# A change to a kernel

A Trainium2 kernel in Tile for eight cores. Each change is traced through the code before it is run; then its result is given, and at the end why.

## The inputs

From the reference program:

~~~python
D_MODEL = 1024
BATCH = 1
SEQ = 512
DEPTH = 2
HEAD_DIM = 64
ATT_HEADS = 6
CONV_GROUPS = 4
RWKV_HEADS = 6
ATT_W = ATT_HEADS * HEAD_DIM
CONV_W = CONV_GROUPS * HEAD_DIM
RWKV_W = RWKV_HEADS * HEAD_DIM
D_MIX = ATT_W + CONV_W + RWKV_W
DIFF_HALF = HEAD_DIM // 2
CONV_K = 3
DECAY_LORA = 64
ICLR_LORA = 64
GATE_LORA = 128
RWKV_SPLITS = (RWKV_W, RWKV_W, RWKV_W, DECAY_LORA, ICLR_LORA, GATE_LORA)
RWKV_COLS = 3 * RWKV_W + DECAY_LORA + ICLR_LORA + GATE_LORA
N_IN = 3 * ATT_W + 3 * CONV_W + RWKV_COLS
D_FF = 4 * D_MODEL
Q_BLOCK = 128
NORM_EPS = 1e-6
GN_EPS = 64e-5
kernel_name = 'hymba_diffattn_shortconv_rwkv7'
_drawn_inputs = setup_float32
def setup_float32(seed: int = 0) -> dict:
    key = jax.random.key(0)
    ks = iter(jax.random.split(key, 32))
    f32 = jnp.float32
    nrm = lambda shape, scale: jax.random.normal(next(ks), shape, f32) * scale
    uni = lambda shape: jax.random.uniform(next(ks), shape, f32)
    L = DEPTH
    return {
        'x': nrm((BATCH, SEQ, D_MODEL), 1.0),
        'norm_mix_g': 1.0 + nrm((L, D_MODEL), 0.02),
        'w_in': nrm((L, D_MODEL, N_IN), D_MODEL ** -0.5),
        'lam_q1': nrm((L, DIFF_HALF), 0.1),
        'lam_k1': nrm((L, DIFF_HALF), 0.1),
        'lam_q2': nrm((L, DIFF_HALF), 0.1),
        'lam_k2': nrm((L, DIFF_HALF), 0.1),
        'subln_g': 1.0 + nrm((L, HEAD_DIM), 0.02),
        'conv_w': nrm((L, CONV_K, CONV_W), CONV_K ** -0.5),
        'shift_mu': uni((L, RWKV_COLS)),
        'rwkv_w0': -6.0 + 5.0 * uni((L, RWKV_W)),
        'rwkv_w_up': nrm((L, DECAY_LORA, RWKV_W), 0.1 * DECAY_LORA ** -0.5),
        'rwkv_a0': nrm((L, RWKV_W), 0.1),
        'rwkv_a_up': nrm((L, ICLR_LORA, RWKV_W), 0.5 * ICLR_LORA ** -0.5),
        'rwkv_g_up': nrm((L, GATE_LORA, RWKV_W), GATE_LORA ** -0.5),
        'rwkv_k_k': 0.85 + nrm((L, RWKV_W), 0.02),
        'rwkv_k_a': 1.0 + nrm((L, RWKV_W), 0.02),
        'rwkv_r_k': nrm((L, RWKV_HEADS, HEAD_DIM), 0.1),
        'lnx_g': 1.0 + nrm((L, RWKV_W), 0.02),
        'lnx_b': nrm((L, RWKV_W), 0.02),
        'w_out': nrm((L, D_MIX, D_MODEL), D_MIX ** -0.5),
        'norm_mlp_g': 1.0 + nrm((L, D_MODEL), 0.02),
        'w_mlp_up': nrm((L, D_MODEL, D_FF), D_MODEL ** -0.5),
        'w_mlp_down': nrm((L, D_FF, D_MODEL), D_FF ** -0.5),
        'final_norm_g': 1.0 + nrm((D_MODEL,), 0.02),
    }
def setup_float32(seed=0):
    import zlib
    import numpy as np
    out = dict(_drawn_inputs(seed))
    spreads = {}
    factors = {'lam_q1': 4.0,
     'subln_g': 4.887,
     'rwkv_w_up': 8.0,
     'rwkv_a0': 3.852,
     'rwkv_k_k': 5.642,
     'rwkv_k_a': 6.025,
     'lnx_g': 8.0,
     'lnx_b': 7.828,
     'final_norm_g': 2.87}
    for name, (base, spread) in spreads.items():
        noise = np.random.default_rng([zlib.crc32(name.encode()), seed]).standard_normal(out[name].shape)
        drawn = base * np.exp(spread * noise) if base else spread * noise
        out[name] = __import__('jax').numpy.asarray(drawn.astype(out[name].dtype))
    for name, factor in factors.items():
        out[name] = (out[name] * factor).astype(out[name].dtype)
    return out
def setup_inputs():
    return {k: jnp.asarray(v).astype(jnp.bfloat16) for k, v in setup_float32(0).items()}
~~~

## The kernel

This version passes the check below.

~~~python
import math
import numpy as np
import ml_dtypes
from concourse import bass, mybir
BF = mybir.dt.bfloat16
F32 = mybir.dt.float32
AF = mybir.ActivationFunctionType
OP = mybir.AluOpType
X = mybir.AxisListType.X
L = 2
T = 512
D = 1024
NK = 8
C1 = -math.exp(-0.5) * 0.5
EPS = 1e-6
GN_EPS = 64e-5
NEG = -1.0e30
GROUPS = [list(range(8))]
SET_B = "natural_log_exp_and_others"
SET_A = "exp_and_others"
def input_shard_spec():
    return {
        "w_mlp_up": (None, None, ("core_a", "core_b", "hbm")),
        "w_mlp_down": (None, ("core_a", "core_b", "hbm"), None),
    }
def _consts():
    i = np.arange(128)
    same = (i[:, None] // 64) == (i[None, :] // 64)
    eye = np.eye(128)
    cols = {}
    parts = []
    def put(name, a):
        cols[name] = (sum(p.shape[1] for p in parts), a.shape[1])
        parts.append(np.asarray(a, np.float32))
    r = i % 64
    c64 = np.arange(64)
    strict_u = (r[:, None] < c64[None, :]).astype(np.float32)
    incl_u = (r[:, None] <= c64[None, :]).astype(np.float32)
    strict_l = (r[:, None] > c64[None, :]).astype(np.float32)
    blk = lambda n: ((r[:, None] // n) == (c64[None, :] // n)).astype(np.float32)
    put("ident", eye)
    put("onesbd", same)
    put("center", eye - same / 64.0)
    put("ones", np.ones((128, 128)))
    put("reset", np.broadcast_to((np.arange(256) % 64 != 0), (128, 256)))
    put("id64", (r[:, None] == c64[None, :]))
    put("m4", np.concatenate([-strict_u * blk(4), -strict_l * blk(4)], 1))
    put("mPBQ", np.concatenate([incl_u, -strict_u, incl_u], 1))
    put("mN", -strict_l)
    put("z16", blk(16) - blk(4))
    put("z64", 1.0 - blk(16))
    put("causal", np.where(i[:, None] >= i[None, :], 0.0, NEG))
    return cols, np.concatenate(parts, 1).astype(ml_dtypes.bfloat16)
def kernel(tc, ins, outs):
    nc = tc.nc
    V, S, G, PE = nc.vector, nc.scalar, nc.gpsimd, nc.tensor
    out = outs[0]
    w_in, w_out = ins["w_in"], ins["w_out"]
    cc_cols, cc_np = _consts()
    const_dram = nc.inline_tensor(cc_np, name="ctab")
    pid = nc.partition_id()
    hd = pid % 6
    with (
        tc.sbuf_pool(name="const", bufs=1) as cp,
        tc.sbuf_pool(name="wts", bufs=1) as wp,
        tc.sbuf_pool(name="act", bufs=1) as ap,
        tc.sbuf_pool(name="work", bufs=1) as kp,
        tc.sbuf_pool(name="work2", bufs=2) as k2,
        tc.psum_pool(name="ps", bufs=4) as pp,
        tc.psum_pool(name="pq", bufs=3) as pq,
        tc.psum_pool(name="po", bufs=1) as po,
    ):
        def ps(shape, dt=F32):
            return pp.tile(shape, dt, name="ps", tag="ps")
        def psq(shape, dt=F32):
            return pq.tile(shape, dt, name="psq", tag="psq")
        NOSYNC = mybir.DependencyInfo(mybir.DependencyClass.NoSync, mybir.DependencyReason.DATA)
        def after(later, earlier):
            tc.add_manual_dep(later.ins, earlier.ins.name, NOSYNC, reason="act table order")
        tabs = {"cur": None, "tail": []}
        def table(name):
            t = S.preload_act_table_set(name)
            for e in tabs["tail"]:
                after(t, e)
            tabs["cur"], tabs["tail"] = t, []
            return t
        def act(*a, **k):
            ins_ = S.activation(*a, **k)
            after(ins_, tabs["cur"])
            tabs["tail"].append(ins_)
            return ins_
        xt = [ap.tile([128, D], BF, name=f"xt{t}") for t in range(4)]
        for t in range(4):
            nc.sync.dma_start(out=xt[t][:], in_=ins["x"][0, t * 128:(t + 1) * 128, :])
        cta = cp.tile([128, 384], BF, name="cta")
        ctb = cp.tile([128, cc_np.shape[1] - 384], BF, name="ctb")
        nc.scalar.dma_start(out=cta[:], in_=const_dram[:, 0:384])
        def con(name):
            o, n = cc_cols[name]
            return cta[:, o:o + n] if o < 384 else ctb[:, o - 384:o - 384 + n]
        class Params:
            def __init__(self, nm, n):
                self.t = cp.tile([n, 128], BF, name="prow" + nm)
                self.n, self.nm, self.row = 0, nm, {}
            def rows(self, name, n):
                self.row[name] = self.n
                self.n += n
                return self.t[self.row[name]:self.n, :]
            def dup(self, name, src):
                r = self.rows(name, L)
                G.dma_start(out=r.rearrange("l (d c) -> l d c", d=2), in_=src.unsqueeze(1).broadcast_to([L, 2, 64]))
            def finish(self):
                n = self.n
                p = ps([128, 128], BF)
                PE.transpose(p[:, 0:n], self.t[0:n, :], con("ident")[0:n, 0:n])
                self.p = cp.tile([128, n], F32, name="prm" + self.nm)
                V.tensor_copy(self.p[:], p[:, 0:n])
            def derive(self, nm, mul, add):
                o = cp.tile([128, self.n], F32, name=nm + self.nm)
                V.tensor_scalar(o[:], self.p[:], mul, add, op0=OP.mult, op1=OP.add)
                return o
        hT = [[ap.tile([128, 2, T + 2], BF, name=f"hT{i}_{l}") for i in range(4)] for l in range(L)]
        for l in range(L):
            for i in range(4):
                G.memset(hT[l][i][:, :, 0:2], 0.0)
        PG, PA, PB = Params("g", 16), Params("a", 18), Params("b", 44)
        mu = ins["shift_mu"]
        G.dma_start(out=PG.rows("gmix", 16), in_=ins["norm_mix_g"].rearrange("l (k p) -> (l k) p", p=128))
        G.dma_start(out=PA.rows("mu_lora", L), in_=mu[:, 1152:1280])
        for j, nm in enumerate(("mu_r", "mu_k", "mu_v")):
            PA.dup(nm, mu[:, bass.ds(hd * 64 + 384 * j, 64)])
        for nm in ("k_k", "w0", "a0", "k_a"):
            PA.dup(nm, ins["rwkv_" + nm][:, bass.ds(hd * 64, 64)])
        PA.dup("r_k", ins["rwkv_r_k"].rearrange("l h d -> l (h d)")[:, bass.ds(hd * 64, 64)])
        G.dma_start(out=PB.rows("mu_g", L), in_=mu[:, 1280:1408])
        for nm in ("lnx_g", "lnx_b"):
            PB.dup(nm, ins[nm][:, bass.ds(hd * 64, 64)])
        PB.dup("subln", ins["subln_g"][:, :])
        G.dma_start(out=PB.rows("conv", 12), in_=ins["conv_w"].rearrange("l j (c p) -> (l j c) p", p=128))
        G.dma_start(out=PB.rows("gmlp", 16), in_=ins["norm_mlp_g"].rearrange("l (k p) -> (l k) p", p=128))
        G.dma_start(out=PB.rows("gfin", 8), in_=ins["final_norm_g"].rearrange("(k p) -> k p", p=128))
        lamt = cp.tile([128, 4, L, 32], BF, name="lamt")
        A0, R0 = 0, 1920
        SP = nc.sync
        def load_a(l):
            w = {}
            wv = w_in[l].rearrange("(k p) n -> p k n", p=128)
            w["in"] = wp.tile([128, NK, 512], BF, name=f"w_in{l}", tag="w_in")
            SP.dma_start(out=w["in"][:, :, 192:320], in_=wv[:, :, R0 + 1152:R0 + 1280])
            for dst, src in ((0, R0 + 384), (64, R0), (128, R0 + 768)):
                SP.dma_start(out=w["in"][:, :, dst:dst + 64], in_=wv[:, :, bass.ds(hd * 64 + src, 64)])
            w["lup"] = wp.tile([128, 64], BF, name=f"lup{l}")
            SP.dma_start(out=w["lup"][0:64, :], in_=ins["rwkv_w_up"][l][:, bass.ds(hd * 64, 64)])
            SP.dma_start(out=w["lup"][64:128, :], in_=ins["rwkv_a_up"][l][:, bass.ds(hd * 64, 64)])
            if l == 0:
                for j, nm in enumerate(("lam_q1", "lam_k1", "lam_q2", "lam_k2")):
                    SP.dma_start(out=lamt[:, j].rearrange("p l d -> p (l d)"),
                                 in_=ins[nm].rearrange("l d -> (l d)").partition_broadcast(128))
                SP.dma_start(out=ctb[:], in_=const_dram[:, 384:])
            for dst, src in ((320, A0), (384, A0 + 384), (448, A0 + 768)):
                SP.dma_start(out=w["in"][:, :, dst:dst + 64], in_=wv[:, :, bass.ds(hd * 64 + src, 64)])
            w["gup"] = wp.tile([128, 384], BF, name=f"gup{l}")
            SP.dma_start(out=w["gup"][:], in_=ins["rwkv_g_up"][l])
            w["cg"] = wp.tile([128, NK, 896], BF, name=f"w_cg{l}", tag="w_cg")
            SP.dma_start(out=w["cg"][:, :, 0:768], in_=wv[:, :, 1152:1920])
            SP.dma_start(out=w["cg"][:, :, 768:896], in_=wv[:, :, R0 + 1280:R0 + 1408])
            return w
        def load_b(l, w, gate=None):
            w["out"] = wp.tile([128, 8, D], BF, name=f"w_out{l}", tag="w_out")
            w["up"] = wp.tile([128, NK, 512], BF, name=f"w_up{l}", tag="w_up")
            w["down"] = wp.tile([128, 4, D], BF, name=f"w_down{l}", tag="w_down")
            if gate is not None:
                for lo, hi, c in ((0, 64, 0), (64, 128, 0), (0, 128, 6)):
                    G.tensor_copy(w["out"][lo:hi, c, 0:1], gate[lo:hi, 0:1])
                G.tensor_copy(w["up"][:, 0, 0:1], gate[:, 0:1])
                G.tensor_copy(w["down"][:, 0, 0:1], gate[:, 0:1])
            SP.dma_start(out=w["out"][0:64, 0:6, :], in_=w_out[l][0:384, :].rearrange("(h c) n -> c h n", c=64))
            SP.dma_start(out=w["out"][64:128, 0:6, :], in_=w_out[l][640:1024, :].rearrange("(h c) n -> c h n", c=64))
            SP.dma_start(out=w["out"][:, 6:8, :], in_=w_out[l][384:640, :].rearrange("(h c) n -> c h n", c=128))
            SP.dma_start(out=w["up"][:], in_=ins["w_mlp_up"][l].rearrange("(k p) n -> p k n", p=128))
            SP.dma_start(out=w["down"][:], in_=ins["w_mlp_down"][l].rearrange("(k p) n -> p k n", p=128))
        w = load_a(0)
        xo = ap.tile([64, D], BF, name="xo")
        nc.sync.dma_start(out=xo[:], in_=ins["x"][0][bass.ds(pid * 64, 64), :])
        load_b(0, w)
        biases = cp.tile([128, 3], F32, name="biases")
        V.memset(biases[:, 0:1], EPS)
        V.memset(biases[:, 1:2], GN_EPS)
        V.memset(biases[:, 2:3], 10.0 * math.log(2.0))
        b_eps, b_gn, b_kk = biases[:, 0:1], biases[:, 1:2], biases[:, 2:3]
        ident, onesbd = con("ident"), con("onesbd")
        table(SET_B)
        ssq = kp.tile([128, 2, 4], F32, name="ssq")
        junk = [ap.tile([128, 512], BF, name="junk", tag=f"junk{i}") for i in range(2)]
        warm = ps([128, 512])
        for t in range(4):
            for _ in range((3, 2, 2, 3)[t]):
                PE.matmul(warm[:], lhsT=xt[t][:, 0:128], rhs=xt[t][:, 0:512], start=True, stop=True)
            S.activation(junk[0][:], xt[t][:, 0:512], AF.Square, accum_out=ssq[:, 0, t:t + 1])
            V.scalar_tensor_tensor(junk[1][:], xt[t][:, 512:1024], 1.0, xt[t][:, 512:1024], op0=OP.mult, op1=OP.mult,
                                   accum_out=ssq[:, 1, t:t + 1])
        V.tensor_add(ssq[:, 0], ssq[:, 0], ssq[:, 1])
        rs0 = kp.tile([128, 4], F32, name="rs0")
        act(rs0[:], ssq[:, 0], AF.Ln, scale=1.0 / D, bias=b_eps)
        act(rs0[:], rs0[:], AF.Exp, scale=-0.5)
        dg = [kp.tile([128, 128], BF, name=f"dg{t}") for t in range(4)]
        for t in range(4):
            V.tensor_scalar(dg[t][:], ident, rs0[:, t:t + 1], 0.0, op0=OP.mult, op1=OP.add)
        PG.finish()
        for k in range(NK):
            p = ps([128, T])
            for t in range(4):
                PE.matmul(p[:, t * 128:(t + 1) * 128], lhsT=xt[t][:, k * 128:(k + 1) * 128], rhs=dg[t][:],
                          start=True, stop=True)
            gk = PG.p[:, k:k + 1]
            if k % 2:
                S.activation(hT[0][k // 2][:, k % 2, 2:T + 2], p[:], AF.Copy, scale=gk)
            else:
                V.tensor_scalar(hT[0][k // 2][:, k % 2, 2:T + 2], p[:], gk, 0.0, op0=OP.mult, op1=OP.add)
        PA.finish()
        omu = {"a": PA.derive("omu", -1.0, 1.0)}
        hpr = PA.derive("hpr", 0.5, 0.0)
        omh = PA.derive("omh", -0.5, 1.0)
        def par(name, i, t=None):
            P = next(q for q in (PG, PA, PB) if name in q.row)
            c = P.row[name] + i
            return (P.p if t is None else t)[:, c:c + 1]
        def par_omu(name, i):
            return par(name, i, omu["a" if name in PA.row else "b"])
        def gcols(gname, l):
            P = next(q for q in (PG, PA, PB) if gname in q.row)
            c = P.row[gname] + l * NK
            return P.p[:, c:c + NK].unsqueeze(2).broadcast_to([128, NK, 64])
        def inv_rms(x_res, power):
            sq = kp.tile([128, NK, 64], BF, name="sq")
            sp = psq([128, 64])
            for i in range(4):
                S.activation(sq[:, 2 * i:2 * i + 2], x_res[:, 2 * i:2 * i + 2], AF.Square)
                for k in range(2 * i, 2 * i + 2):
                    PE.matmul(sp[:], lhsT=con("ones"), rhs=sq[:, k, :], start=k == 0, stop=k == NK - 1)
            r = kp.tile([128, 64], F32, name="rstd")
            act(r[:], sp[:], AF.Ln, scale=1.0 / D, bias=b_eps)
            act(r[:], r[:], AF.Exp, scale=power)
            return r, sq
        def norm_to(x_res, gname, l, dst):
            xg = kp.tile([128, NK, 64], F32, name="xg")
            for i in range(4):
                V.tensor_mul(xg[:, 2 * i:2 * i + 2], x_res[:, 2 * i:2 * i + 2], gcols(gname, l)[:, 2 * i:2 * i + 2])
            r, sq = inv_rms(x_res, -0.5)
            n = NK // len(dst)
            for i in range(len(dst)):
                V.tensor_mul(dst[i][:], xg[:, n * i:n * i + n], r[:].unsqueeze(1).broadcast_to([128, n, 64]))
            return sq
        def keep_warm(rhs, n):
            p = ps([128, rhs.shape[-1]])
            for _ in range(n):
                PE.matmul(p[:], lhsT=con("ones"), rhs=rhs, start=True, stop=True)
        def allgather(dst, src, view, repeat="R p k t -> S p k (R t)"):
            with tc.collective(replica_groups=GROUPS, shared_outs=[d[:] for d in dst], sems=len(dst)) as c:
                for i in range(len(dst)):
                    inc = c.remote_dma_broadcast_einops(view(dst[i]), src[i][:], remote_sem=c.sems[i],
                                                        repeat=repeat)
                    c.wait_inc(c.sems[i], inc, acquire=[dst[i][:]])
        for l in range(L):
            h = hT[l]
            if l > 0:
                hn = [kp.tile([128, 2, 64], BF, name=f"hn{i}") for i in range(4)]
                sq = norm_to(res, "gmix", l, hn)
                keep_warm(sq[:].rearrange("p k t -> p (k t)"), 10)
                allgather(h, hn, lambda d: d[:, :, 2:T + 2])
            table(SET_A)
            def hk(k, c0, n):
                return h[k // 2][:, k % 2, c0:c0 + n]
            def mixed(p, nm, dst, dve=False):
                tmp = k2.tile([128, 256], F32, name="mixtmp")
                if dve:
                    V.tensor_scalar(tmp[:], p[:, 0:256], par(nm, l), 0.0, op0=OP.mult, op1=OP.add)
                else:
                    S.activation(tmp[:], p[:, 0:256], AF.Copy, scale=par(nm, l))
                V.scalar_tensor_tensor(dst, p[:, 1:257], par_omu(nm, l), tmp[:], op0=OP.mult, op1=OP.add)
            projs = []
            def proj_fold(c0):
                p = ps([128, 257])
                for k in range(NK):
                    for hf in range(2):
                        projs.append(PE.matmul(p[hf * 64:hf * 64 + 64, :], lhsT=w["in"][:, k, c0:c0 + 64],
                                               rhs=hk(k, 1 + 256 * hf, 257), start=k == 0, stop=k == NK - 1))
                return p
            zk = kp.tile([128, 256], BF, name="zk")
            zr = kp.tile([128, 256], BF, name="zr")
            zv = kp.tile([128, 256], BF, name="zv")
            zl = kp.tile([128, 512], BF, name="zl")
            th = kp.tile([64, 512], BF, name="th")
            lps = [ps([128, 257]) for _ in range(2)]
            for k in range(NK):
                for hf in range(2):
                    PE.matmul(lps[hf][:], lhsT=w["in"][:, k, 192:320], rhs=hk(k, 1 + 256 * hf, 257),
                              start=k == 0, stop=k == NK - 1)
            for hf in range(2):
                mixed(lps[hf], "mu_lora", zl[:, hf * 256:hf * 256 + 256])
                act(th[:, hf * 256:hf * 256 + 256], zl[0:64, hf * 256:hf * 256 + 256], AF.Tanh)
            pk = proj_fold(0)
            mixed(pk, "mu_k", zk[:], dve=True)
            zkk = kp.tile([128, 256], BF, name="zkk")
            V.tensor_scalar(zkk[:], zk[:], par("k_k", l), 0.0, op0=OP.mult, op1=OP.add)
            sqk = kp.tile([128, 256], BF, name="sqk")
            V.tensor_mul(sqk[:], zkk[:], zkk[:])
            wps, aps = ps([128, 256]), ps([128, 256])
            for hf in range(2):
                PE.matmul(wps[hf * 64:hf * 64 + 64, :], lhsT=w["lup"][0:64, :], rhs=th[:, hf * 256:hf * 256 + 256],
                          start=True, stop=True)
            for hf in range(2):
                PE.matmul(aps[hf * 64:hf * 64 + 64, :], lhsT=w["lup"][64:128, :],
                          rhs=zl[64:128, hf * 256:hf * 256 + 256], start=True, stop=True)
            tw = kp.tile([128, 256], F32, name="tw")
            tw_i = act(tw[:], wps[:], AF.Tanh, scale=0.5, bias=par("w0", l, hpr))
            ta = kp.tile([128, 256], BF, name="ta")
            after(act(ta[:], aps[:], AF.Tanh, scale=0.5, bias=par("a0", l, hpr)), tw_i)
            table(SET_B)
            ssp = ps([128, 256])
            PE.matmul(ssp[:], lhsT=onesbd, rhs=sqk[:], start=True, stop=True)
            ssm = kp.tile([128, 256], F32, name="ssm")
            V.tensor_scalar_max(ssm[:], ssp[:], 1e-24)
            act(ssm[:], ssm[:], AF.Ln, scale=float(2 ** 20))
            nkk = kp.tile([128, 256], BF, name="nkk")
            nkk_i = act(nkk[:], ssm[:], AF.Exp, scale=-0.5, bias=b_kk)
            pr, pv = proj_fold(64), proj_fold(128)
            ho = [kp.tile([128, 2, 66], BF, name=f"ho{i}") for i in range(4)]
            for i in range(4):
                G.tensor_copy(ho[i][:], h[i][:, :, bass.ds(pid * 64, 66)])
            qkp = psq([128, T])
            for k in range(NK):
                after(PE.matmul(qkp[:], lhsT=w["in"][:, k, 320:448], rhs=hk(k, 2, T), start=k == 0, stop=k == NK - 1), projs[2 * NK - 1])
            vp = psq([128, 4, 64])
            for t in range(4):
                for k in range(NK):
                    after(PE.matmul(vp[:, t, :], lhsT=hk(k, 2 + t * 128, 128), rhs=w["in"][:, k, 448:512],
                                    start=k == 0, stop=k == NK - 1), projs[2 * NK - 1])
            cgp = psq([128, 7, 66])
            def conv_proj(*ms):
                for m in ms:
                    for k in range(NK):
                        PE.matmul(cgp[:, m, :], lhsT=w["cg"][:, k, m * 128:m * 128 + 128], rhs=ho[k // 2][:, k % 2, :],
                                  start=k == 0, stop=k == NK - 1)
            tw1 = kp.tile([128, 256], F32, name="tw1")
            V.tensor_scalar(tw1[:], tw[:], 1.0, 0.0, op0=OP.add, op1=OP.add)
            cs = kp.tile([128, 256], F32, name="cs")
            V.tensor_tensor_scan(cs[:], con("reset"), tw1[:], 0.0, op0=OP.mult, op1=OP.add)
            din = kp.tile([128, 4, 66], BF, name="din")
            G.memset(din[:, :, 0:2], 1.0)
            cs4 = cs[:].rearrange("p (c t) -> p c t", c=4)
            dinv = kp.tile([128, 256], BF, name="dinv")
            dinv_i = act(dinv[:], cs[:], AF.Exp, scale=-C1)
            after(dinv_i, nkk_i)
            after(act(din[:, :, 2:66], cs4, AF.Exp, scale=C1), dinv_i)
            dc = kp.tile([128, 4], F32, name="dc")
            act(dc[:], cs4[:, :, 63], AF.Exp, scale=C1)
            av = kp.tile([128, 256], BF, name="av")
            V.tensor_scalar(av[:], ta[:], 0.5, 0.5, op0=OP.mult, op1=OP.add)
            kkn = kp.tile([128, 256], BF, name="kkn")
            V.tensor_mul(kkn[:], zkk[:], nkk[:])
            bt = kp.tile([128, 256], BF, name="bt")
            V.tensor_mul(bt[:], kkn[:], av[:])
            be = kp.tile([128, 256], BF, name="be")
            V.tensor_mul(be[:], bt[:], dinv[:])
            kr = kp.tile([128, 3, 4, 64], BF, name="kr")
            G.tensor_copy(kr[:, 2], con("id64").unsqueeze(1).broadcast_to([128, 4, 64]))
            V.tensor_mul(kr[:, 0], kkn[:].rearrange("p (c t) -> p c t", c=4), din[:, :, 1:65])
            n4x = kp.tile([128, 2, 2, 2, 64], BF, name="n4x")
            nn_ = kp.tile([128, 2, 2, 64], BF, name="nn_")
            pbq = kp.tile([128, 3, 2, 2, 64], BF, name="pbq")
            pns = []
            for hf in range(2):
                hs = slice(hf * 64, hf * 64 + 64)
                pn = ps([128, 2, 2, 64])
                for j in range(2):
                    for q in range(2):
                        c4, qs = j * 2 + q, slice(q * 64, q * 64 + 64)
                        ts = slice(c4 * 64, c4 * 64 + 64)
                        PE.matmul(pn[qs, 0, j, :], lhsT=be[hs, ts], rhs=kr[hs, 0, c4, :], start=True, stop=True)
                        PE.matmul(pn[qs, 1, j, :], lhsT=kr[hs, 0, c4, :], rhs=be[hs, ts], start=True, stop=True)
                V.tensor_mul(n4x[:, :, :, hf, :], pn[:], con("m4").rearrange("p (a c) -> p a c", a=2).unsqueeze(2)
                             .broadcast_to([128, 2, 2, 64]))
                pns.append(pn)
            conv_proj(0, 1)
            for hf in range(2):
                V.tensor_mul(nn_[:, :, hf, :], pns[hf][:, 1], con("mN").unsqueeze(1).broadcast_to([128, 2, 64]))
            km = kp.tile([128, 256], BF, name="km")
            V.tensor_scalar(km[:], ta[:], par("k_a", l, hpr), par("k_a", l, omh), op0=OP.mult, op1=OP.add)
            kd = kp.tile([128, 256], BF, name="kd")
            V.tensor_mul(kd[:], zk[:], km[:])
            kh = kp.tile([128, 256], BF, name="kh")
            V.tensor_mul(kh[:], kd[:], dinv[:])
            mixed(pr, "mu_r", zr[:])
            V.tensor_mul(kr[:, 1], zr[:].rearrange("p (c t) -> p c t", c=4), din[:, :, 2:66])
            mixed(pv, "mu_v", zv[:])
            for hf in range(2):
                hs = slice(hf * 64, hf * 64 + 64)
                pa = ps([128, 3, 2, 64])
                for j in range(2):
                    for q in range(2):
                        c4, qs = j * 2 + q, slice(q * 64, q * 64 + 64)
                        ts = slice(c4 * 64, c4 * 64 + 64)
                        PE.matmul(pa[qs, 0, j, :], lhsT=be[hs, ts], rhs=kr[hs, 1, c4, :], start=True, stop=True)
                        PE.matmul(pa[qs, 1:3, j, :], lhsT=kh[hs, ts], rhs=kr[hs, 0:2, c4, :], start=True, stop=True)
                V.tensor_mul(pbq[:, :, :, hf, :], pa[:], con("mPBQ").rearrange("p (a c) -> p a c", a=3).unsqueeze(2)
                             .broadcast_to([128, 3, 2, 64]))
            if l > 0:
                load_b(l, w, kh)
            conv_proj(2)
            def g4(m):
                return m.unsqueeze(1).broadcast_to([128, 4, 64])
            pT, bT, qT_ = (pbq[:, i].rearrange("p j h c -> p (j h) c") for i in range(3))
            nN = nn_[:].rearrange("p j h c -> p (j h) c")
            n4t, n4 = (n4x[:, i].rearrange("p j h c -> p (j h) c") for i in range(2))
            def quad(nm, *lead):
                return kp.tile([128, *lead, 4, 64], BF, name=nm)
            def qmm(o, g0, *pairs):
                for i in range(2):
                    for n, (lhsT, rhs) in enumerate(pairs):
                        for q in range(2):
                            qs = slice(q * 64, q * 64 + 64)
                            PE.matmul(o[qs, i], lhsT=ident[qs, qs] if lhsT is None else lhsT[qs, g0 + i, :],
                                      rhs=rhs[qs, g0 + i], start=n == 0, stop=n == len(pairs) - 1, skip_group_check=True)
            def evac(hh, dst, src):
                (V.tensor_copy if hh else S.copy)(dst, src)
            n4p = quad("n4p", 2)
            V.tensor_add(n4p[:].rearrange("p a g c -> p (a g) c"), n4x[:].rearrange("p a j h c -> p (a j h) c"),
                         con("id64").unsqueeze(1).broadcast_to([128, 8, 64]))
            z16, z64 = quad("z16"), quad("z64")
            G.tensor_mul(z16[:], nN, g4(con("z16")))
            z64_i = G.tensor_mul(z64[:], nN, g4(con("z64")))
            tkp = ps([128, 3, 2, 128], BF)
            for i, src in ((0, None), (1, be), (2, kh)):
                for j in range(2):
                    in_ = kr[:, 0, 2 * j:2 * j + 2, :].rearrange("p c t -> p (c t)") if i == 0 else src[:, j * 128:j * 128 + 128]
                    PE.transpose(tkp[:, i, j, :], in_, ident)
            rr = kp.tile([128, 4, 128], BF, name="rr")
            S.activation(rr[:, :, 0:64], tkp[:, 0].rearrange("p j (h c) -> p (j h) c", h=2), AF.Copy, scale=-1.0)
            bkt = kp.tile([128, 2, 4, 64], BF, name="bkt")
            S.copy(bkt[:].rearrange("p a g c -> p (a g c)"), tkp[:, 1:3].rearrange("p a j c -> p (a j c)"))
            vtp = ps([128, 2, 128])
            for j in range(2):
                PE.matmul(vtp[:, j, :], lhsT=zv[:, j * 128:j * 128 + 128], rhs=con("center"), start=True, stop=True)
            vt = quad("vt")
            S.copy(vt[:], vtp[:].rearrange("p j (h c) -> p (j h) c", h=2))
            sqt, x4, mm_, mp2 = quad("sqt"), quad("x4", 2), quad("mm_", 2), quad("mp2", 2)
            x16t, m6, m6s = quad("x16t"), quad("m6", 2), quad("m6s")
            r0, r1, wu = (kp.tile([128, 4, 128], BF, name=nm) for nm in ("r0", "r1", "wu"))
            HH = [(hh, 2 * hh, slice(2 * hh, 2 * hh + 2)) for hh in range(2)]
            for hh, g0, gs in HH:
                p = ps([128, 2, 64])
                qmm(p, g0, (n4, n4t))
                S.copy(sqt[:, gs], p[:])
            for hh, g0, gs in HH:
                p = ps([128, 2, 64])
                qmm(p, g0, (bT, vt))
                S.copy(rr[:, gs, 64:128], p[:])
            conv_proj(3)
            for hh, g0, gs in HH:
                p = ps([128, 2, 2, 64])
                qmm(p[:, 0], g0, (n4p[:, 1], sqt))
                qmm(p[:, 1], g0, (sqt, n4p[:, 1]))
                V.tensor_add(x4[:, :, gs], p[:], n4p[:, :, gs])
            conv_proj(4)
            for hh, g0, gs in HH:
                p = ps([128, 2, 2, 64])
                qmm(p[:, 0], g0, (z16, x4[:, 0]))
                qmm(p[:, 1], g0, (x4[:, 0], z16))
                evac(hh, mm_[:, :, gs], p[:])
            conv_proj(5)
            for hh, g0, gs in HH:
                p = ps([128, 2, 2, 64])
                qmm(p[:, 0], g0, (mm_[:, 1], mm_[:, 0]))
                qmm(p[:, 1], g0, (None, x4[:, 1]), (mm_[:, 0], x4[:, 1]))
                evac(hh, mp2[:, :, gs], p[:])
            conv_proj(6)
            if l == 0:
                PB.finish()
                omu["b"] = PB.derive("omu", -1.0, 1.0)
                lp = cp.tile([128, 2, L, 32], F32, name="lp")
                G.tensor_mul(lp[:, 0], lamt[:, 0], lamt[:, 1])
                G.tensor_mul(lp[:, 1], lamt[:, 2], lamt[:, 3])
                ls = cp.tile([128, 2, L], F32, name="ls")
                V.reduce_sum(ls[:].rearrange("p a l -> p (a l)"), lp[:].rearrange("p a l d -> p (a l) d"), axis=X)
                le = cp.tile([128, 2, L], F32, name="le")
                S.activation(le[:], ls[:], AF.Exp)
                nlam = cp.tile([128, L], F32, name="nlam")
                V.tensor_sub(nlam[:], le[:, 1], le[:, 0])
                sub_g = cp.tile([128, L], F32, name="sub_g")
                for y in range(L):
                    li = 0.8 - 0.6 * math.exp(-0.3 * y)
                    V.tensor_scalar(nlam[:, y:y + 1], nlam[:, y:y + 1], -li, 0.0, op0=OP.add, op1=OP.add)
                    V.tensor_scalar(sub_g[:, y:y + 1], par("subln", y), 1.0 - li, 0.0, op0=OP.mult, op1=OP.add)
            for hh, g0, gs in HH:
                p = ps([128, 2, 64])
                qmm(p, g0, (None, x4[:, 0]), (x4[:, 1], mm_[:, 0]), (mp2[:, 1], mp2[:, 0]))
                evac(hh, x16t[:, gs], p[:])
            for hh, g0, gs in HH:
                p = ps([128, 2, 2, 64])
                qmm(p[:, 0], g0, (z64, x16t))
                qmm(p[:, 1], g0, (x16t, z64))
                evac(hh, m6[:, :, gs], p[:])
                p = ps([128, 2, 128])
                qmm(p, g0, (x16t, rr))
                evac(1 - hh, r0[:, gs], p[:])
            for hh, g0, gs in HH:
                p = ps([128, 2, 64])
                qmm(p, g0, (m6[:, 1], m6[:, 0]))
                evac(hh, m6s[:, gs], p[:])
                p = ps([128, 2, 128])
                qmm(p, g0, (None, r0), (m6[:, 0], r0))
                evac(1 - hh, r1[:, gs], p[:])
            for hh, g0, gs in HH:
                p = ps([128, 2, 128])
                qmm(p, g0, (None, r1), (m6s, r1))
                evac(hh, wu[:, gs], p[:])
            wk, uv = wu[:, :, 0:64], wu[:, :, 64:128]
            gm = kp.tile([128, 2, 2, 2, 64], BF, name="gm")
            nn = kp.tile([128, 2, 2, 64], F32, name="nn")
            yi = kp.tile([128, 2, 2, 64], F32, name="yi")
            mgs, mns = [], []
            for _ in range(2):
                mgs.append(ps([128, 2, 2, 64]))
                mns.append(ps([128, 2, 2, 64]))
            for g in range(4):
                j, hs = g // 2, slice((g % 2) * 64, (g % 2) * 64 + 64)
                for o, i, a, b, st, sp in ((mgs, 1, wk, bkt[:, 0], True, True), (mns, 0, bkt[:, 1], vt, True, False),
                                           (mns, 0, bkt[:, 0], uv, False, True), (mgs, 0, wk, pT, True, True),
                                           (mns, 1, vt, qT_, True, False), (mns, 1, uv, pT, False, True)):
                    for q in range(2):
                        qs = slice(q * 64, q * 64 + 64)
                        PE.matmul(o[q][hs, i, j, :], lhsT=a[qs, g, :], rhs=b[qs, g, :], start=st, stop=sp,
                                  skip_group_check=True)
            for q in range(2):
                mg, mn = mgs[q], mns[q]
                V.tensor_add(gm[:, :, :, q, :], mg[:], kr[:, 1:3].rearrange("p i (j q) t -> p i j q t", j=2)[:, :, :, q, :])
                for j in range(2):
                    S.activation(nn[:, j, q, :], mn[:, 0, j, :], AF.Copy, scale=dc[:, 2 * j + q:2 * j + q + 1])
                S.copy(yi[:, :, q, :], mn[:, 1])
            gT, mt = gm[:, 0], gm[:, 1]
            st = kp.tile([128, 4, 64], BF, name="st")
            G.memset(st[0:64, 0, :], 0.0)
            V.tensor_copy(st[0:64, 1, :], nn[0:64, 0, 0, :])
            for c in range(1, 7):
                hf, j, q = c // 4, (c % 4) // 2, c % 2
                hs = slice(hf * 64, hf * 64 + 64)
                n = c + 1
                ds = slice((n // 4) * 64, (n // 4) * 64 + 64)
                sp = ps([128, 64])
                PE.matmul(sp[hs, :], lhsT=mt[hs, j, q, :], rhs=st[hs, c % 4, :], start=True, stop=True)
                V.scalar_tensor_tensor(st[ds, n % 4, :], sp[hs, :], dc[hs, c % 4:c % 4 + 1], nn[hs, j, q, :],
                                       op0=OP.mult, op1=OP.add)
            rk = kp.tile([128, 256], BF, name="rk")
            G.tensor_mul(rk[:], zr[:], kd[:])
            G.tensor_scalar(rk[:], rk[:], par("r_k", l), 0.0, op0=OP.mult, op1=OP.add)
            bop = ps([128, 256])
            PE.matmul(bop[:], lhsT=onesbd, rhs=rk[:], start=True, stop=True)
            bv = kp.tile([128, 256], F32, name="bv")
            V.tensor_mul(bv[:], bop[:], zv[:])
            bv2 = kp.tile([128, 256], F32, name="bv2")
            G.tensor_scalar(bv2[:], bv[:], par("lnx_b", l), 0.0, op0=OP.add, op1=OP.add)
            yps = ps([128, 4, 64])
            for c in range(4):
                for hf in range(2):
                    hs = slice(hf * 64, hf * 64 + 64)
                    PE.matmul(yps[hs, c, :], lhsT=st[hs, c, :], rhs=gT[hs, c // 2, c % 2, :], start=True, stop=True,
                              skip_group_check=True)
            ysb = kp.tile([128, 256], F32, name="ysb")
            V.tensor_add(ysb[:], yps[:].rearrange("p c t -> p (c t)"), yi[:].rearrange("p j q t -> p (j q t)"))
            ysq = kp.tile([128, 256], BF, name="ysq")
            ysq_i = S.activation(ysq[:], ysb[:], AF.Square)
            vrp = ps([128, 256])
            PE.matmul(vrp[:], lhsT=onesbd, rhs=ysq[:], start=True, stop=True)
            yr = kp.tile([128, 256], F32, name="yr")
            act(yr[:], vrp[:], AF.Ln, scale=1.0 / 64, bias=b_gn)
            act(yr[:], yr[:], AF.Exp, scale=-0.5)
            yg = kp.tile([128, 256], F32, name="yg")
            V.tensor_scalar(yg[:], ysb[:], par("lnx_g", l), 0.0, op0=OP.mult, op1=OP.add)
            V.tensor_mul(yg[:], yg[:], yr[:])
            send = kp.tile([128, T], BF, name="send")
            for hf in range(2):
                hs = slice(hf * 64, hf * 64 + 64)
                V.tensor_add(send[64:128, hf * 256:hf * 256 + 256], yg[hs, :], bv2[hs, :])
            qT = kp.tile([64, T], BF, name="qT")
            kT = kp.tile([64, T], BF, name="kT")
            S.activation(qT[:], qkp[0:64, :], AF.Copy, scale=32 ** -0.5)
            S.copy(kT[:], qkp[64:128, :])
            va = kp.tile([128, 4, 64], BF, name="va")
            S.copy(va[:], vp[:])
            op_ = po.tile([128, 256], F32, name="op_")
            def scores(i):
                nk = (i + 1) * 128
                qs = slice(i * 128, nk)
                sums = k2.tile([128, 2], F32, name="sums")
                nm = k2.tile([128, 2], F32, name="nm")
                probs = []
                for n in range(2):
                    rs = slice(n * 32, n * 32 + 32)
                    sp = psq([128, T])
                    if i:
                        PE.matmul(sp[:, 0:i * 128], lhsT=qT[rs, qs], rhs=kT[rs, 0:i * 128], start=True, stop=True)
                    PE.matmul(sp[:, qs], lhsT=ident, rhs=con("causal"), start=True, stop=False)
                    PE.matmul(sp[:, qs], lhsT=qT[rs, qs], rhs=kT[rs, qs], start=False, stop=True)
                    V.tensor_reduce(nm[:, n:n + 1], sp[:, 0:nk], axis=X, op=OP.max, negate=True)
                    e = k2.tile([128, T], BF, name=f"prob{n}")
                    act(e[:, 0:nk], sp[:, 0:nk], AF.Exp, bias=nm[:, n:n + 1], accum_out=sums[:, n:n + 1])
                    probs.append(e)
                return i, sums, probs
            def weighted(i, sums, probs):
                nk = (i + 1) * 128
                rc = k2.tile([128, 2], F32, name="rc")
                V.reciprocal(rc[:], sums[:])
                V.tensor_mul(rc[:, 1:2], rc[:, 1:2], nlam[:, l:l + 1])
                dd = [k2.tile([128, 128], BF, name=f"dd{n}") for n in range(2)]
                for n in range(2):
                    (G if n else V).tensor_scalar(dd[n][:], ident, rc[:, n:n + 1], 0.0, op0=OP.mult, op1=OP.add)
                tp = psq([128, T])
                for kb in range(i + 1):
                    ks = slice(kb * 128, kb * 128 + 128)
                    PE.matmul(tp[:, ks], lhsT=probs[0][:, ks], rhs=dd[0][:], start=True, stop=False)
                    PE.matmul(tp[:, ks], lhsT=probs[1][:, ks], rhs=dd[1][:], start=False, stop=True)
                pt = k2.tile([128, T], BF, name="pt")
                S.copy(pt[:, 0:nk], tp[:, 0:nk])
                hf = i // 2
                for kb in range(i + 1):
                    PE.matmul(op_[hf * 64:hf * 64 + 64, (i % 2) * 128:(i % 2) * 128 + 128], lhsT=va[:, kb, :],
                              rhs=pt[:, kb * 128:kb * 128 + 128], start=kb == 0, stop=kb == i)
            def conv_gate():
                cs_ = kp.tile([128, 7, 66], F32, name="cgs")
                S.copy(cs_[:], cgp[:])
                zz = kp.tile([128, 2, 66], F32, name="zz")
                after(G.tensor_mul(zz[:], cs_[:, 2:4], cs_[:, 4:6]), z64_i)
                conv = kp.tile([128, 2, 64], BF, name="conv")
                cys = [kp.tile([128, 2, 64], F32, name=f"cy{jj}") for jj in range(3)]
                for jj in range(3):
                    c0 = PB.row["conv"] + (l * 3 + jj) * 2
                    G.tensor_mul(cys[jj][:], zz[:, :, jj:jj + 64], PB.p[:, c0:c0 + 2].unsqueeze(2).broadcast_to([128, 2, 64]))
                G.tensor_add(cys[0][:], cys[0][:], cys[1][:])
                G.tensor_add(cys[0][:], cys[0][:], cys[2][:])
                G.tensor_mul(conv[:], cys[0][:], cs_[:, 0:2, 2:66])
                zg = kp.tile([128, 64], F32, name="zg")
                V.tensor_scalar(zg[:], cs_[:, 6, 1:65], par("mu_g", l), 0.0, op0=OP.mult, op1=OP.add)
                V.scalar_tensor_tensor(zg[:], cs_[:, 6, 2:66], par_omu("mu_g", l), zg[:], op0=OP.mult, op1=OP.add)
                act(zg[:], zg[:], AF.Exp, scale=-1.0)
                V.tensor_scalar(zg[:], zg[:], 1.0, 0.0, op0=OP.add, op1=OP.add)
                sg = kp.tile([128, 64], BF, name="sg")
                V.reciprocal(zg[:], zg[:])
                V.tensor_copy(sg[:], zg[:])
                return sg, conv
            ahead = None
            for i in (3, 2, 1, 0):
                now = scores(i)
                if ahead is not None:
                    weighted(*ahead)
                ahead = now
                if i == 1:
                    sg, conv = conv_gate()
            weighted(*ahead)
            osq = kp.tile([128, 256], BF, name="osq")
            after(S.activation(osq[:], op_[:], AF.Square), ysq_i)
            og = kp.tile([128, 256], BF, name="og")
            after(S.activation(og[:], op_[:], AF.Copy, scale=sub_g[:, l:l + 1]), ysq_i)
            ovp = psq([128, 256])
            PE.matmul(ovp[:], lhsT=onesbd, rhs=osq[:], start=True, stop=True)
            orr = kp.tile([128, 256], BF, name="orr")
            orl = kp.tile([128, 256], F32, name="orl")
            act(orl[:], ovp[:], AF.Ln, scale=1.0 / 64, bias=b_eps)
            act(orr[:], orl[:], AF.Exp, scale=-0.5)
            for hf in range(2):
                hs = slice(hf * 64, hf * 64 + 64)
                V.tensor_mul(send[0:64, hf * 256:hf * 256 + 256], og[hs, :], orr[hs, :])
            gtp = psq([128, 6, 64])
            for s in range(6):
                PE.matmul(gtp[64:128, s, :], lhsT=w["gup"][:, s * 64:s * 64 + 64], rhs=sg[:], start=True, stop=True)
            keep_warm(og[:], 9)
            gate = kp.tile([128, 6, 64], BF, name="gate")
            V.tensor_copy(gate[64:128], gtp[64:128])
            if l == 0:
                res = ap.tile([128, NK, 64], F32, name="res0")
                rp = psq([128, NK, 64], BF)
                for k in range(NK):
                    PE.transpose(rp[:, k, :], xo[:, k * 128:(k + 1) * 128], ident[0:64, 0:64])
                V.tensor_copy(res[:], rp[:])
            w_next = load_a(l + 1) if l + 1 < L else None
            recv = ap.tile([128, 8, 64], BF, name=f"recv{l}")
            with tc.collective(replica_groups=GROUPS, shared_outs=[recv[:]], sems=1) as c:
                inc = c.remote_dma_broadcast_einops(recv[:], send[:].rearrange("p (s t) -> p s t", s=8),
                                                    remote_sem=c.sems[0], rearrange="R p S t -> S p R t")
                c.wait_inc(c.sems[0], inc, acquire=[recv[:]])
            xps = [psq([128, 2, 64]) if i < 3 else ps([128, 2, 64]) for i in range(4)]
            mixd = kp.tile([128, 6, 64], BF, name="mixd")
            S.copy(mixd[0:64], recv[0:64, 0:6, :])
            V.tensor_mul(mixd[64:128], recv[64:128, 0:6, :], gate[64:128])
            res1 = ap.tile([128, NK, 64], F32, name=f"resm{l}")
            hm = [kp.tile([128, 2, 64], BF, name=f"hm{i}") for i in range(4)]
            for i in range(4):
                for s in (6, 7, 0, 1, 2, 3, 4, 5):
                    for m in range(2):
                        ms = slice((i * 2 + m) * 128, (i * 2 + m) * 128 + 128)
                        PE.matmul(xps[i][:, m, :], lhsT=w["out"][:, s, ms],
                                  rhs=mixd[:, s, :] if s < 6 else conv[:, s - 6, :],
                                  start=s == 6 and m == 0, stop=s == 5, skip_group_check=True)
                V.tensor_add(res1[:, 2 * i:2 * i + 2], xps[i][:], res[:, 2 * i:2 * i + 2])
                V.tensor_mul(hm[i][:], res1[:, 2 * i:2 * i + 2], gcols("gmlp", l)[:, 2 * i:2 * i + 2])
            hM = [ap.tile([128, 2, T], BF, name=f"hM{i}_{l}", tag=f"hM{i}") for i in range(4)]
            allgather(hM, hm, lambda d: d[:])
            r2, _ = inv_rms(res1, -1.0)
            hid = [kp.tile([128, T], BF, name=f"hid{m}") for m in range(4)]
            up_ps = [ps([128, T]) for _ in range(4)]
            for i in range(4):
                for m in range(4):
                    for k in range(2 * i, 2 * i + 2):
                        PE.matmul(up_ps[m][:], lhsT=w["up"][:, k, m * 128:m * 128 + 128], rhs=hM[i][:, k % 2, :],
                                  start=k == 0, stop=k == NK - 1)
            for m in range(4):
                rl = k2.tile([128, T], BF, name="rl")
                S.activation(rl[:], up_ps[m][:], AF.Relu)
                V.tensor_mul(hid[m][:], rl[:], rl[:])
            res2 = ap.tile([128, NK, 64], F32, name=f"resf{l}")
            part = [ap.tile([128, 8, 2, 64], BF, name=f"part{i}_{l}", tag=f"part{i}") for i in range(4)]
            rcv = [ap.tile([128, 8, 2, 64], BF, name=f"rcv{i}_{l}", tag=f"rcv{i}") for i in range(4)]
            with tc.collective(replica_groups=GROUPS, shared_outs=[r[:] for r in rcv], sems=4) as cx:
                for i in range(4):
                    for m in range(2):
                        p = ps([128, T])
                        for k in range(4):
                            PE.matmul(p[:], lhsT=w["down"][:, k, (i * 2 + m) * 128:(i * 2 + m) * 128 + 128],
                                      rhs=hid[k][:], start=k == 0, stop=k == 3)
                        src = p[:].rearrange("p (s t) -> p s t", s=8)
                        if i == 3 and m == 1:
                            S.copy(part[i][:, 0:4, m, :], src[:, 0:4])
                            V.tensor_copy(part[i][:, 4:8, m, :], src[:, 4:8])
                        elif m % 2:
                            V.tensor_copy(part[i][:, :, m, :], src)
                        else:
                            S.copy(part[i][:, :, m, :], src)
                    inc = cx.remote_dma_broadcast_einops(rcv[i][:].rearrange("p r m t -> p r (m t)"),
                                                         part[i][:].rearrange("p s m t -> p s (m t)"),
                                                         remote_sem=cx.sems[i], rearrange="R p S f -> S p R f")
                    cx.wait_inc(cx.sems[i], inc, acquire=[rcv[i][:]])
            for i in range(4):
                p = psq([128, 2, 64])
                for r in range(8):
                    PE.matmul(p[:].rearrange("p m t -> p (m t)"), lhsT=ident,
                              rhs=rcv[i][:, r].rearrange("p m t -> p (m t)"), start=r == 0, stop=r == 7)
                sc = k2.tile([128, 2, 64], F32, name="sc")
                V.tensor_mul(sc[:], p[:], r2[:].unsqueeze(1).broadcast_to([128, 2, 64]))
                V.tensor_add(res2[:, i * 2:i * 2 + 2, :], sc[:], res1[:, i * 2:i * 2 + 2, :])
            res, w = res2, w_next
        fall = [wp.tile([64, 8, 512], BF, name=f"fall{i}", tag="w_out" if i else "w_cg") for i in range(2)]
        fn = [kp.tile([128, 4, 64], BF, name=f"fn{i}") for i in range(2)]
        norm_to(res, "gfin", 0, fn)
        ft = [kp.tile([64, 512], BF, name=f"ft{i}") for i in range(2)]
        for i in range(2):
            fp = psq([64, 512], BF)
            for k in range(4):
                PE.transpose(fp[:, k * 128:k * 128 + 128], fn[i][:, k, :], ident)
            (V.tensor_copy if i else S.copy)(ft[i][:], fp[:])
        allgather(fall, ft, lambda d: d[:], "R p f -> S p R f")
        for i in range(2):
            nc.sync.dma_start(out=out[0][:, i * 512:i * 512 + 512].rearrange("(r p) f -> p r f", p=64), in_=fall[i][:])
~~~

## The check

Each version is built for the chip and then run in the instruction-level simulator with its race detector on. The run must end, and the outputs must be finite and agree with the reference within bounds. A version can fail by a data race, a semaphore race, a deadlock, NaN or inf, wrong values, a read of memory that it has not written, or a refusal by the build. The simulator fills memory that was never written with NaN and refuses most reads of bytes that still belong to an earlier tile. Tile gives a tile its slot at its first write; tiles of one tag take their slots in the order in which the code first writes them, while other ready work may be reordered; a deadlock over slots is found when the kernel is built.

## Change 1, to the kernel above

~~~diff
--- before.py
+++ after.py
@@ -2,6 +2,7 @@
 import numpy as np
 import ml_dtypes
 from concourse import bass, mybir
+from concourse.replica_groups import get_dma_mask_from_physical, logical_to_physical_core_id
 BF = mybir.dt.bfloat16
 F32 = mybir.dt.float32
 AF = mybir.ActivationFunctionType
@@ -192,10 +193,12 @@
         table(SET_B)
         ssq = kp.tile([128, 2, 4], F32, name="ssq")
         junk = [ap.tile([128, 512], BF, name="junk", tag=f"junk{i}") for i in range(2)]
+        fill = kp.tile([128, 512], BF, name="fill")
+        V.memset(fill[:], 1.0)
         warm = ps([128, 512])
+        for _ in range(18):
+            PE.matmul(warm[:], lhsT=fill[:, 0:128], rhs=fill[:], start=True, stop=True)
         for t in range(4):
-            for _ in range((3, 2, 2, 3)[t]):
-                PE.matmul(warm[:], lhsT=xt[t][:, 0:128], rhs=xt[t][:, 0:512], start=True, stop=True)
             S.activation(junk[0][:], xt[t][:, 0:512], AF.Square, accum_out=ssq[:, 0, t:t + 1])
             V.scalar_tensor_tensor(junk[1][:], xt[t][:, 512:1024], 1.0, xt[t][:, 512:1024], op0=OP.mult, op1=OP.mult,
                                    accum_out=ssq[:, 1, t:t + 1])
@@ -748,7 +751,7 @@
                 V.tensor_mul(sc[:], p[:], r2[:].unsqueeze(1).broadcast_to([128, 2, 64]))
                 V.tensor_add(res2[:, i * 2:i * 2 + 2, :], sc[:], res1[:, i * 2:i * 2 + 2, :])
             res, w = res2, w_next
-        fall = [wp.tile([64, 8, 512], BF, name=f"fall{i}", tag="w_out" if i else "w_cg") for i in range(2)]
+        fall = [wp.tile([64, 7, 512], BF, name=f"fall{i}", tag="w_out" if i else "w_cg") for i in range(2)]
         fn = [kp.tile([128, 4, 64], BF, name=f"fn{i}") for i in range(2)]
         norm_to(res, "gfin", 0, fn)
         ft = [kp.tile([64, 512], BF, name=f"ft{i}") for i in range(2)]
@@ -757,6 +760,21 @@
             for k in range(4):
                 PE.transpose(fp[:, k * 128:k * 128 + 128], fn[i][:, k, :], ident)
             (V.tensor_copy if i else S.copy)(ft[i][:], fp[:])
-        allgather(fall, ft, lambda d: d[:], "R p f -> S p R f")
+        with tc.collective(replica_groups=GROUPS, shared_outs=[d[:] for d in fall], sems=2) as c:
+            for arm in tc.SwitchCoreId([mybir.EngineType.Pool]):
+                chip = arm.logical - arm.logical % 8
+                cores = [logical_to_physical_core_id(chip + q, arm.node_id_4) for q in range(8)]
+                masks = [get_dma_mask_from_physical(q, cores[0]) for q in cores]
+                rank = arm.logical % 8
+                if not rank:
+                    c.wait_entry_barrier(synchronizes=[d[:] for d in fall])
+                for i in range(2):
+                    if rank:
+                        c.remote_dma(fall[i][:, rank - 1, :], ft[i][:], remote_sem=c.sems[i], pid=cores[0] % 8,
+                                     routing_id=arm.pa.rid, dma_engine_mask=masks[rank])
+                    else:
+                        c.wait_inc(c.sems[i], sum(m.bit_count() for m in masks[1:]), acquire=[fall[i][:]])
         for i in range(2):
-            nc.sync.dma_start(out=out[0][:, i * 512:i * 512 + 512].rearrange("(r p) f -> p r f", p=64), in_=fall[i][:])
+            cols = slice(i * 512, i * 512 + 512)
+            nc.sync.dma_start(out=out[0, 0:64, cols], in_=ft[i][:])
+            nc.sync.dma_start(out=out[0, 64:512, cols].rearrange("(r p) f -> p r f", p=64), in_=fall[i][:])
~~~

### Trace

1. The hunks, in order.
- Import: two helper names, `get_dma_mask_from_physical` and `logical_to_physical_core_id`.
- Warm-up: a new tile `fill` [128,512] BF in pool `work`, set by a VectorE memset. Eighteen matmuls read it into `warm`, a `ps` slot. The ten matmuls that read `xt` go.
- `fall`: [64,8,512] becomes [64,7,512], with tags `w_cg` and `w_out` kept.
- Final gather: the all-to-all broadcast becomes a gather to rank 0 inside `tc.SwitchCoreId([Pool])`, with two semaphores.
- Output: rows 0:64 come from `ft[i]` and rows 64:512 from `fall[i]`.

2. Is `fill` written before it is read? `V.memset(fill[:], 1.0)` covers all 512 columns and 128 partitions. The matmuls read `fill[:, 0:128]` as stationary and `fill[:]` as moving operand, both bf16 in SBUF. The VectorE-to-TensorE edge is an ordinary tile dependency.

3. What does `warm` hold? Each of the 18 matmuls has `start=True, stop=True` and writes 512 fp32, which is 2048 bytes or one bank. Every value is 128, and nothing reads it. The slot comes from tag `ps` with 4 slots, and its last accessor is the eighteenth matmul, so a later `ps` tile can take it. The TensorE page says matmuls complete in program order, so rewriting one bank from one row tile is ordered.

4. Did the removed matmuls order anything? They only read `xt[t]`. The Square, the `scalar_tensor_tensor` and the `dg` matmuls each carry their own dependency on the `xt` load. No wait depended on the removed block.

5. Does 1024 bytes more fit? Bytes per partition, with padding to 32:
- `const`: cta 768, ctb 2176, three prow tiles 768, three prm tiles 352, derived tables 480, lamt 512, lp 512, six small tiles about 160, giving 5728.
- `wts`: 8192 + 256 + 1536 + 14336 + 16384 + 8192 + 8192 = 57088.
- `act`: xt 8192, hT 8 × 2080 = 16640, xo 2048, junk 2048, res0 2048, recv 2048, resm 4096, hM 8192, resf 4096, part 8192, rcv 8192, giving 65792.
- `work`: tiles through `kr` 20992; through `wu` 38912; through `va` 52224; through `orl` 59360; through `hid` 66016; with `fn` and `ft` 69088.
- `work2`: 2 × 6240 = 12480.

The sum is 210176. With `fill` it is 211200. The SBUF page of the Trainium skill leaves about 208 KiB, or 212992, so about 1792 bytes remain. It fits, narrowly.

6. Does the smaller `fall` alter a slot? It needs 7 × 512 × 2 = 7168 bytes. The tags take the maximum of 14336 and 16384, set by the weights, so the slots do not change.

7. Rank mapping. For arm logical 0, `chip` = 0 and `rank` = 0. For logical 1, `rank` = 1 and the target is `fall[i][:, 0, :]`. For logical 4, the target is slot 3; for logical 7, slot 6. Seven senders fill slots 0 to 6 with no overlap. Each slice is [64,512], equal to `ft[i][:]`. `pid=cores[0] % 8` names rank 0 in every arm.

8. Are the output rows right on rank 0? `ft[i]` is the transpose of this core's 64 tokens, so `out[0, 0:64, cols]` gets tokens 0 to 63. `out[0, 64:512, cols]` splits as r=7, p=64, and r=0 takes slot 0, from rank 1, tokens 64 to 127. r=6 takes slot 6, from rank 7, tokens 448 to 511. The two DRAM ranges are disjoint, and columns 0:512 and 512:1024 are covered by i = 0 and 1.

9. Can a sender write into rank 0's `fall` while rank 0 still reads its weights there? The last readers are the `w["cg"]` and `w["out"]` matmuls of layer 1. Those precede rank 0's share of the MLP exchanges in data flow: its `hm` needs the `w["out"]` products, and every sender's `norm_to` needs `rcv` from rank 0, whose `part` derives from those products. The `conv_proj` results also feed `sg` and `conv`, hence `mixd` and `xps`. So for data already causally past the exchange, the weight reads are finished before any sender can form `ft`. The collective's own entry barrier is the formal order. Rank 0, which sends nothing, calls `c.wait_entry_barrier` explicitly; whether `remote_dma` waits on it by itself is not in the printed code. The passing `allgather` calls no barrier by hand before its remote writes, which fits a wait inside the send but does not prove it.

10. Semaphore counts. Rank 0 waits on `c.sems[i]` for `sum(m.bit_count() for m in masks[1:])`, the engines used by all seven senders. The DMA page says each participating engine posts +1 after its data. If a masked remote DMA posts once per engine in its mask, the wait needs every sender's full count, so no partial arrival meets it. The two gathers use separate semaphores. Mask semantics are in unseen lines.

11. Can it hang? Senders never call `wait_inc`, and their semaphores receive nothing from these transfers. Rank 0 needs seven senders, and each reaches its arm after the same earlier collectives. No sender waits on another's data here, so no cycle appears among these transfers.

12. What do ranks 1 to 7 read in `in_=fall[i][:]`? Their own `fall` gets no data: the only writes go to rank 0. Their slots still hold the layer-1 `w_cg` or `w_out` bytes, all of which were written and are finite. That DMA copies stale weights to their own `out`. Does this fail? In the one trace shared by all cores, `shared_outs` declares the tile as an output and one arm acquires it, so the tile has its slot and the output DMA an ordering edge. Whether the simulator's ownership test on those cores counts the bytes as belonging to `fall` or to the earlier weights is not decided by the printed lines. If it counts per-core writes, the read is refused.

13. Is the `out` of ranks 1 to 7 compared? Rows 0:64 on rank 3 would hold tokens 192 to 255, which the code plainly accepts: `ft[i]` goes to `out[0, 0:64]` on every core. The design is coherent only when rank 0's `out` is the result, and the printed check does not say which core's output is taken.

14. Weighing. No certain fault follows from the printed lines. The riskiest new access is `in_=fall[i][:]` on ranks 1 to 7, and only the declaration `shared_outs=[d[:] for d in fall]` speaks for it; a refusal there would be met first. Next come wrong values through those cores' `out`, then a race should `remote_dma` not take the entry barrier. On rank 0, shapes, slots, counts and rows agree. The forecast is a pass, with the stale read on the other cores as the main reservation.

Verdict before the run: it passes the check (chance of passing: 60 in 100).

### Result

The version read memory that it had not written, or went out of bounds.

~~~text
concourse.bass_interp.WorkerFailure: Worker process crashed during simulation: 2 (exit code 1), 3 (exit code 1), 4 (exit code 1), 8 (exit code 1)
Worker 2 raised RuntimeError: Attempt to read data for sbuf tensor fall0_2683 (id: 361) accessed memory that's potentially conflicting with
- w_cg1_1199 (line 165, id: 170)
(The other workers' errors are in this exception's `raised`, and on stderr.)
~~~

## Trying a fix

Step 12 found this fault: Worker 2's read of `fall0_2683` (id 361) meets bytes of `w_cg1_1199` (line 165, id 170). A repair must give `fall` bytes of its own on every core; a memset of both tiles does so and also keeps each output row written.

~~~diff
--- before.py
+++ after.py
@@ -753,4 +753,6 @@
             res, w = res2, w_next
         fall = [wp.tile([64, 7, 512], BF, name=f"fall{i}", tag="w_out" if i else "w_cg") for i in range(2)]
+        for i in range(2):
+            G.memset(fall[i][:], 0.0)
         fn = [kp.tile([128, 4, 64], BF, name=f"fn{i}") for i in range(2)]
         norm_to(res, "gfin", 0, fn)
~~~

The memset writes all 64 partitions and 7 × 512 columns before the collective, so the later read on ranks 1 to 7 finds zeros belonging to `fall`. No space is added. The new risk is on rank 0, where the memset must precede the seven remote writes; the entry barrier over `shared_outs` likely orders it, as it must order the older weight reads. A comparison of other cores' `out` would still fail. Chance of passing: 77 in 100.

The patched version passed the check.

The run confirms that `G.memset(fall[i][:], 0.0)` ends the refused read; the patched version was not run on a chip. The patch keeps the gather to rank 0 and gives the read on ranks 1 to 7 filler instead of stale bytes; it quiets the check and supplies no token rows there. Ranks 1 to 7 now copy zeros into rows 64:512 of their own `out`, and the pass shows that those rows are not compared with the reference. The try's "A repair must give `fall` bytes of its own on every core" is too strict: leaving out the read of `fall[i][:]` on ranks 1 to 7 would remove the refused read too. That the entry barrier orders the memset was a guess at left-out lines.

## Why change 1 failed

The rule is the check's own: most reads of bytes that still belong to an earlier tile are refused, this one among them. `c.wait_inc(..., acquire=[fall[i][:]])` declares a count and moves no data, and the join pads the other arms' totals. It therefore supplies nothing to ranks 1 to 7, where `in_=fall[i][:]` still reads.

In the passing kernel the `allgather` pushed all eight slots of `fall` to every core, and every core acquired them.

On a chip (not run), the failing version would copy stale, finite weights into rows 64:512 of `out` on ranks 1 to 7. Rank 0's seven slots are all filled by the pushes, so a result taken from rank 0 would not depend on those bytes.

The trace in hindsight. Step 12 reached the exact read, then left it as "not decided by the printed lines". The check's text points to a refusal: the simulator "refuses most reads of bytes that still belong to an earlier tile", and the printed message shows that this read is one of them. The step's own facts, "the only writes go to rank 0" and slots still holding the layer-1 bytes, already met that condition. That the old bytes "were written and are finite" does not matter, and `shared_outs=[d[:] for d in fall]` with an acquire in one arm is a declaration, not a write on the other seven cores. Step 14 then wrote "No certain fault follows" and forecast a pass.

Step 10 treats `wait_inc` as a wait; it only declares a count that later accesses of `fall` wait for. Step 5 says "six small tiles": there are five (`biases`, `ls`, `le`, `nlam`, `sub_g`), 160 bytes, so its total of 211200 stands. The race that step 14 feared, should `remote_dma` not take the entry barrier, was not reported in the run of the patched version; the failing run crashed on the read, so its silence shows nothing either way.

To carry over. When an all-core gather becomes a push to one rank, check every core that still reads the destination tile for a write landing in its own copy; an acquire in one arm or a `shared_outs` entry supplies no bytes.
